# A change to a kernel

A Trainium2 kernel in raw Bass. Each change is traced through the code before it is run; then its result is given, and at the end why.

## The inputs

From the reference program:

~~~python
D_MODEL = 1024
BATCH = 1
SEQ = 256
DEPTH = 2
EPS = 1e-6
HEAD_DIM = 64
Q_BLOCK = 128
LRU_WIDTH = 512
LRU_BLOCKS = 8
LRU_BLOCK = LRU_WIDTH // LRU_BLOCKS
CONV_WIDTH = 4
LRU_C = 8.0
NSA_HEADS = 8
NSA_KV_GROUPS = 2
NSA_HPG = NSA_HEADS // NSA_KV_GROUPS
CMP_LEN = 32
CMP_STRIDE = 16
CMP_HIDDEN = 128
SLC_LEN = 64
SLC_TOPN = 8
WIN = 512
FORCE_SCORE = 1e4
DSA_HEADS = 16
DSA_KV_HEADS = 2
DSA_HPG = DSA_HEADS // DSA_KV_HEADS
IDX_HEADS = 8
IDX_DIM = 64
IDX_TOPK_MAX = 256
D_FF = -(-8 * D_MODEL // (3 * 256)) * 256
NSA_Q = NSA_HEADS * HEAD_DIM
NSA_KV = NSA_KV_GROUPS * HEAD_DIM
IN0_SIZES = (LRU_WIDTH, LRU_WIDTH, NSA_Q, NSA_KV, NSA_KV, NSA_KV, NSA_KV, NSA_KV, NSA_KV, NSA_HEADS * 3)
IN0 = sum(IN0_SIZES)
MIX0 = LRU_WIDTH + NSA_Q
IN1_SIZES = (DSA_HEADS * HEAD_DIM, DSA_KV_HEADS * HEAD_DIM, DSA_KV_HEADS * HEAD_DIM, IDX_HEADS * IDX_DIM, IDX_DIM, IDX_HEADS)
IN1 = sum(IN1_SIZES)
MIX1 = DSA_HEADS * HEAD_DIM
CTX_LEN = 256
GRID_W = 64
SGU_HEADS = 4
def setup_inputs(seed=0):
    out = dict(first_inputs(seed))
    for name, value in second_inputs(seed + 1).items():
        if name != "x":
            out[name + "_2"] = value
    return out
def setup_inputs(seed=0):
    import zlib
    import numpy as np
    out = dict(_drawn_inputs(seed))
    spreads = {}
    factors = {'l0_norm_mix': 3.662,
     'l0_norm_ffn': 3.116,
     'l0_mod_b': 3.351,
     'l0_conv_b': 5.316,
     'l0_lru_ba': 8.0,
     'l0_lru_bx': 8.0,
     'l0_cmp_pe_k': 6.521,
     'l0_cmp_w1_k': 2.673,
     'l1_norm_mix': 3.104,
     'l1_norm_ffn': 3.239,
     'l1_mod_b': 3.961,
     'ctx_2': 3.563,
     'b_ada_2': 4.067,
     'sgu_norm_2': 8.0,
     'b_sgu_2': 8.0,
     'q_lora_norm_2': 8.0,
     'kv_lora_norm_2': 8.0,
     'q_norm_2': 8.0,
     'k_norm_2': 8.0}
    for name, (base, spread) in spreads.items():
        noise = np.random.default_rng([zlib.crc32(name.encode()), seed]).standard_normal(out[name].shape)
        drawn = base * np.exp(spread * noise) if base else spread * noise
        out[name] = __import__('jax').numpy.asarray(drawn.astype(out[name].dtype))
    for name, factor in factors.items():
        out[name] = (out[name] * factor).astype(out[name].dtype)
    return out
~~~

## The kernel

This version passes the check below. Parts that the changes do not touch are left out, as marked.

~~~python
from contextlib import ExitStack
import numpy as np
import concourse.bass as bass
from concourse import mybir
F32 = mybir.dt.float32
ACT = mybir.ActivationFunctionType
ALU = mybir.AluOpType
X = mybir.AxisListType.X
P = 128
D = 1024
DC = D // P
T = 256
NT = T // P
F = 2816
FC = F // P
EPS = 1e-6
HD = 64
TAKEN = -3e38
NEG = -1e30
FLOOR = -1e20
LRU = 512
LC = LRU // P
CMP_LEN, CMP_STRIDE = 32, 16
NBLK = (T - CMP_LEN) // CMP_STRIDE + 1
TOPK = min(256, T // 4)
IDX_HEADS = 8
NE, CAP, DE = 16, 2 * T // 16, 512
GE = P // CAP
NG = NE // GE
MH, NOPE, ROPE = 4, 128, 64
QKD = NOPE + ROPE
SLOTS = 6
SLOT = 4096
C_DFTN, C_DFTD = 0, 1024
C_CMP = C_DFTD + 256
C_CAUSAL = C_CMP + NT * 256
C_IDENT = C_CAUSAL + P
C_IOTA = C_IDENT + P
C_ROPE = C_IOTA + CAP
C_END = C_ROPE + 2 * T + P
VEC_NAMES = [
# ... lines 42 to 46 left out
VEC_ROWS = {"l0_mod_b": 48, "l1_mod_b": 48, "l0_norm_mix": 8, "l0_norm_ffn": 8, "l1_norm_mix": 8,
# ... lines 48 to 50 left out
HEAD_VECS = {"q_nope": ("q_norm_2", 0, NOPE), "q_rope": ("q_norm_2", NOPE, ROPE),
             "k_nope": ("k_norm_2", 0, NOPE), "k_rope": ("k_norm_2", NOPE, ROPE)}
def ffn_pieces(layer, extra):
    out, extra = [], list(extra)
    steps = -(-F // 512)
    per = -(-len(extra) // steps)
    for s in range(steps):
        out += [("wg", layer, s), ("wu", layer, s), ("wd", layer, s)]
        out += extra[:per]
        del extra[:per]
    return out
def ada_after(extra):
    out, step = {}, -1
    for key in ffn_pieces(0, extra):
        step += key[0] == "wg"
        if key[0] == "ada":
            f = min(4 * step + 3, FC - 1)
            out[f] = out.get(f, 0) + 1
    return out
def ada(matrix, first=0, end=12):
    return [("ada", matrix, s) for s in range(first, end)]
ADA_AT = {
    "start": ada(0, 0, 4),
    "lru": ada(0, 4, 8),
    "attention0": ada(0, 8, 12) + ada(1, 0, 4),
    "ffn0": ada(1, 4, 12) + ada(2, 0, 4),
    "norm1": ada(2, 4, 5),
    "attention1": ada(2, 5, 12) + ada(3, 0, 1),
    "ffn1": ada(3, 1, 12),
}
def weight_pieces():
# ... lines 82 to 98 left out
def program(nc, A):
    ctx = ExitStack()
    with ctx:
        def sb(name, cols):
            return ctx.enter_context(nc.sbuf_tensor(name, [P, cols], F32))
        def sem(name):
            return ctx.enter_context(nc.semaphore(name))
# ... lines 106 to 117 left out
        SCR = 19456
        scr = sb("scr", SCR)
        banks = [ctx.enter_context(nc.psum_tensor(f"bank{i}", [P, 512], F32)) for i in range(8)]
        def v3(t, o, a, b):
            return t[:, o:o + a * b].rearrange("p (a b) -> p a b", a=a)
# ... lines 123 to 137 left out
        def vec(name, c=0, n=1):
            return vecs[:, vcol[name] + c:vcol[name] + c + n]
        MODO = [0, 48, 96, 192]
        def mod(matrix, seg, c, n=1, cond=0):
            if matrix < 2:
                o = MODO[matrix] + seg * 8 + c
                return mods[:, o:o + n]
            o = MODO[matrix] + (seg * 8 + c) * 2 + cond
            return mods[:, o:o + 2 * n - 1:2] if n > 1 else mods[:, o:o + 1]
        def ac(i, c=0, n=1):
            return acol[:, i * 8 + c:i * 8 + c + n]
# ... lines 149 to 153 left out
        def dmas_of(key):
            if key[0] == "out" and key[1:] == (0, 1) or key[0] == "out" and key[1] == 1:
                return 2
            if key[0] == "moe" and key[2] == 2:
                return GE
            return n_dma.get(key[0], 1)
# ... lines 160 to 163 left out
        def slot(k):
            return ring[:, (k % SLOTS) * SLOT:(k % SLOTS + 1) * SLOT]
# ... lines 166 to 170 left out
        pe_to_dve, dve_read = sem("pe_to_dve"), sem("dve_read")
        pe_to_act, act_read = sem("pe_to_act"), sem("act_read")
        pe_phase, act_phase, dve_phase = sem("pe_phase"), sem("act_phase"), sem("dve_phase")
        dve_chain, act_chain = sem("dve_chain"), sem("act_chain")
# ... lines 175 to 180 left out
        ada_rows, ada_copied = sem("ada_rows"), sem("ada_copied")
        ada_cols, ada_read = sem("ada_cols"), sem("ada_read")
        gu_ready, silu_ready, act_ready = sem("gate_up_ready"), sem("silu_ready"), sem("act_ready")
        acc_ready = sem("acc_ready")
        scores_ready, negmax_ready, exp_done = sem("scores_ready"), sem("negmax_ready"), sem("exp_done")
        probs_ready, turned, turned_copied = sem("probs_ready"), sem("turned"), sem("turned_copied")
        index_added = sem("index_added")
        xs_ready, gu_done, hid_silu, hid_ready = sem("xs_ready"), sem("gu_done"), sem("hid_silu"), sem("hid_ready")
        hid_turned, hid_copied, y_ready, y_read = sem("hid_turned"), sem("hid_copied"), sem("y_ready"), sem("y_read")
        class Arena:
            def __init__(self, at=0):
                self.at = at
            def take(self, *shape):
                n = 1
                for s in shape:
                    n *= s
                ap = scr[:, self.at:self.at + n]
                self.at += n
                assert self.at <= SCR, self.at
                if len(shape) == 2:
                    ap = ap.rearrange("p (a b) -> p a b", a=shape[0])
                elif len(shape) == 3:
                    ap = ap.rearrange("p (a b c) -> p a b c", a=shape[0], b=shape[1])
                return ap
# ... lines 205 to 301 left out
        def source(key):
            kind = key[0]
            def cols(w, o, n):
                return [((0, P), (0, DC * n), w[:, o:o + n].rearrange("(c p) n -> p c n", p=P))]
            if kind == "ada":
                m, s = key[1:]
                w = A[f"l{m}_mod_w"] if m < 2 else A["w_ada_2"][m - 2]
# ... lines 309 to 355 left out
        def moe_source(layer, kind, group, s, j):
            name = ("w_gate_2", "w_up_2", "w_down_2")[kind]
            w = A[name][layer].rearrange("(g e) (s p) n -> g e s p n", e=GE, p=P)
            if kind < 2:
                return w[group, j, 2 * s:2 * s + 2].rearrange("s p n -> p s n")
            return w[group, j, s]
        @block.sync
        def _(sp):
# ... lines 364 to 377 left out
            for n, (a, first, m) in HEAD_VECS.items():
                o = vcol[n] - 2 * P
                for copy in range(P // m):
                    sp.dma_start(vec_rows[o:o + 2, 2, copy * m:(copy + 1) * m], A[a][:, first:first + m])\
                        .then_inc(loads, 16)
            for i, n in enumerate(("l0_cmp_pe_k", "l0_cmp_pe_v")):
# ... lines 384 to 389 left out
            def load_rows(layer):
                sp.dma_start(sgu_gain, A["sgu_norm_2"][layer:layer + 1, :].to_broadcast([P, 256]))\
                    .then_inc(row_loads, 16)
                for h in range(MH):
                    lo = h % 2 * HD
                    sp.dma_start(sgu_bias[lo:lo + HD, h // 2, :],
                                 A["b_sgu_2"][layer, h:h + 1, :].to_broadcast([HD, P])).then_inc(row_loads, 16)
# ... lines 397 to 417 left out
                    if len(src.shape) == 3:
                        dst = dst.rearrange("p (a b) -> p a b", a=src.shape[1])
                    sp.dma_start(dst, src).then_inc(slot_loaded[k % SLOTS], 16)
                k += 1
                if key == ("mla", 0) \
                        and ("mla", 0) not in pieces[:k - 1]:
                    sp.wait_ge(ada_cols, 48)
                    for l in range(2):
                        sp.dma_start(v3(wrt, l * P, DC, NE),
                                     A["w_router_2"][l].rearrange("(c p) n -> p c n", p=P))\
                            .then_inc(row_loads, 16)
                    load_rows(0)
                if key == ("mla", 1) and pieces[k - 3][0] == "moe":
                    sp.wait_ge(slots_released, k - 2)
                    load_rows(1)
            sp.wait_ge(out_copied, DC // 2)
            sp.dma_start(A["out"][0].rearrange("(t p) d -> p t d", p=P), tok_in[:, :, :]).then_inc(stored, 16)
            sp.wait_ge(stored, 16)
        N_LOADS = 16 * (1 + sum(len(n) for n in VEC_NAMES) + 6 + 4 + 2 + 1)
        LAYERS = 2
        def nsa_units():
            return [(qt, c, g) for qt in range(NT) for c in range(4) for g in range(2)]
        def dsa_units():
            return [(qt, cp, g) for qt in range(NT) for cp in range(4) for g in range(2)]
        def mla_units():
            return [(qt, h) for qt in range(NT) for h in range(MH)]
        @block.tensor
        def _(pe):
            n = {"dve": 0, "act": 0, "columns_read": 0, "piece": 0, "phase": 0, "ln": 0, "unit": 0, "ada": 0, "gu": 0,
                 "squares": 0, "h": 0, "turned": 0, "from_act": 0, "from_dve": 0}
            ada_log = []
            owed = []
            def mm(out, lhsT, rhs, start=True, stop=True, signal=None):
                ins = nc.tensor.matmul(out, lhsT, rhs, start=start, stop=stop, skip_group_check=True)
                if signal is not None:
                    ins.then_inc(signal, 1)
                elif owed:
                    owed.pop(0)
                    ins.then_inc(slots_released, 1)
                return ins
            def turn(out, in_, signal=None):
                k = in_.shape[0]
                ins = nc.tensor.transpose(out, in_, ident[0:k, 0:k])
                if signal is not None:
                    ins.then_inc(signal, 1)
                return ins
            def barrier():
                n["phase"] += 1
                pe.drain().then_inc(pe_phase, 1)
                pe.wait_ge(act_phase, n["phase"])
                pe.wait_ge(dve_phase, n["phase"])
            def from_dve():
                n["from_dve"] += 1
                pe.wait_ge(dve_made_for_pe, n["from_dve"])
            def from_act():
                n["from_act"] += 1
                pe.wait_ge(act_made_for_pe, n["from_act"])
            def bank_for_dve():
                k = n["dve"]
                n["dve"] += 1
                if k >= 2:
                    pe.wait_ge(dve_read, k - 1)
                return banks[k % 2]
            def bank_for_act():
                k = n["act"]
                n["act"] += 1
                if k >= 2:
                    pe.wait_ge(act_read, k - 1)
                if n["turned"] > n["columns_read"]:
                    pe.wait_ge(ada_read, n["turned"])
                    n["columns_read"] = n["turned"]
                return banks[2 + k % 2]
            def use(key):
                k = n["piece"]
                assert pieces[k] == key, (pieces[k], key)
                n["piece"] += 1
                pe.wait_ge(slot_loaded[k % SLOTS], landed[k])
                return slot(k)
            def release():
                owed.append(1)
            def settle():
                while owed:
                    owed.pop(0)
                    pe.drain().then_inc(slots_released, 1)
            def norm(sq, modulated=True):
                b = bank_for_dve()
                for c in range(DC):
                    n["squares"] += 1
                    pe.wait_ge(squares_ready, n["squares"])
                    mm(b[:, 0:T], ones[:, :], sq[:, c, :], start=(c == 0), stop=(c == DC - 1),
                       signal=pe_to_dve if c == DC - 1 else None)
                if modulated:
                    n["h"] += 1
            def wait_h(c):
                pe.wait_ge(h_ready, (n["h"] - 1) * DC + c + 1)
            def to_T(out, w, o, m, h=hT, signal=None):
                for c in range(DC):
                    mm(out, w[:, c, o:o + m], h[:, c, :], start=(c == 0), stop=(c == DC - 1),
                       signal=signal if c == DC - 1 else None)
            def to_tok(out, w, o, m, t, h=hT, signal=None):
                for c in range(DC):
                    mm(out, h[:, c, t * P:(t + 1) * P], w[:, c, o:o + m], start=(c == 0),
                       stop=(c == DC - 1), signal=signal if c == DC - 1 else None)
            def ada_columns():
                k = n["ada"] - 1
                matrix, s = ada_log[-1]
                lo, m = (0, 1) if matrix < 2 else (1, 2)
                pe.wait_ge(ada_copied, k + 1)
                if k >= 1:
                    pe.wait_ge(ada_read, k)
                for j in range(4):
                    mm(banks[3][:, j * m:(j + 1) * m], brow[:, (k % 2) * 512 + j * P:(k % 2) * 512 + (j + 1) * P],
                       selector[:, lo:lo + m], signal=ada_cols if j == 3 else None)
            def ada_pieces(keys, turn_last=True):
                for key in keys:
                    w = use(key).rearrange("p (c n) -> p c n", c=DC)
                    k = n["ada"]
                    if k >= 1:
                        pe.wait_ge(ada_copied, k)
                    for c in range(DC):
                        j = c % 4
                        mm(banks[2][32 * j:32 * j + 32, :], csil[:, c, :], w[:, c, :], start=(c < 4),
                           stop=(c >= 4), signal=ada_rows if c == DC - 1 else None)
                    release()
                    if n["ada"] > n["turned"]:
                        ada_columns()
                        n["turned"] += 1
                    n["ada"] += 1
                    ada_log.append(key[1:])
                if turn_last and n["ada"] > n["turned"]:
                    ada_columns()
                    n["turned"] += 1
            def accumulate(out_bank0, lhs, rhs, first, last):
                for c in range(DC):
                    b = banks[out_bank0 + c // 2]
                    mm(b[:, (c % 2) * T:(c % 2 + 1) * T], lhs[:, c * P:(c + 1) * P], rhs,
                       start=first and c % 2 == 0, stop=last,
                       signal=acc_ready if last and c == DC - 1 else None)
            def mixed():
                pe.wait_ge(dve_read, n["dve"])
                pe.wait_ge(exp_done, n["unit"])
                pe.wait_ge(turned_copied, n["unit"])
            def out_proj(keys, y):
                for half, key in enumerate(keys):
                    w = use(key).rearrange("p (c n) -> p c n", c=4)
                    for k in range(4):
                        accumulate(4, w[:, k, :], y[:, half * 4 + k, :], half == 0 and k == 0,
                                   half == 1 and k == 3)
                    release()
            def ffn(layer, extra):
                keys = ffn_pieces(layer, extra)
                steps = -(-F // 512)
                def down(f, wdp, k, rel):
                    pe.wait_ge(act_ready, f_base + f + 1)
                    accumulate(4, wdp[:, k, :], actT[:, f % 4, :], f == 0, f == FC - 1)
                    if rel:
                        release()
                f_base = n["gu"]
                at = 0
                for s in range(steps):
                    nf = min(4, FC - 4 * s)
                    wg = use(("wg", layer, s))[:, 0:DC * nf * P].rearrange("p (c n) -> p c n", c=DC)
                    wu = use(("wu", layer, s))[:, 0:DC * nf * P].rearrange("p (c n) -> p c n", c=DC)
                    for k in range(nf):
                        f = 4 * s + k
                        b = banks[(f_base + f) % 2]
                        if f >= 2:
                            pe.wait_ge(act_ready, f_base + f - 1)
                        elif f == 0:
                            pe.wait_ge(dve_read, n["dve"])
                        for c in range(DC):
                            if f == 0:
                                wait_h(c)
                            mm(b[:, 0:T], wg[:, c, k * P:(k + 1) * P], hT[:, c, :], start=(c == 0),
                               stop=(c == DC - 1))
                        for c in range(DC):
                            mm(b[:, T:2 * T], wu[:, c, k * P:(k + 1) * P], hT[:, c, :],
                               start=(c == 0), stop=(c == DC - 1),
                               signal=gu_ready if c == DC - 1 else None)
                        if k > 0:
                            if k == 1:
                                wd = use(("wd", layer, s))[:, 0:nf * D].rearrange("p (c n) -> p c n", c=nf)
                            down(f - 1, wd, k - 1, False)
                    release()
                    release()
                    down(4 * s + nf - 1, wd, nf - 1, True)
                    at += 3
                    mods_ = []
                    while at < len(keys) and keys[at][0] == "ada":
                        mods_.append(keys[at])
                        at += 1
                    ada_pieces(mods_, s == steps - 1)
                n["gu"] += FC
                settle()
            def attention(N, S, V, n_blocks, pt_, pr_, fill=()):
                u0 = n["unit"]
                for i in range(N + 2):
                    if i < N:
                        u = u0 + i
                        if u >= 2:
                            pe.wait_ge(exp_done, u - 1)
                        S(i, banks[4 + u % 2])
                    if 1 <= i <= N:
                        u = u0 + i - 1
                        pe.wait_ge(probs_ready, u + 1)
                        if u >= 2:
                            pe.wait_ge(turned_copied, u - 1)
                        nb = n_blocks(i - 1)
                        for b in range(nb):
                            turn(banks[6 + u % 2][:, b * P:(b + 1) * P],
                                 pr_[:, u % 2, b * P:(b + 1) * P], turned if b == nb - 1 else None)
                    if i >= 2:
                        u = u0 + i - 2
                        pe.wait_ge(turned_copied, u + 1)
                        V(i - 2, pt_[:, u % 2, :])
                    if fill and i % 2 == 1 and i // 2 < len(fill):
                        ada_pieces([fill[i // 2]], i // 2 == len(fill) - 1)
                n["unit"] += N
            pe.wait_ge(loads, N_LOADS)
            from_dve()
            b = bank_for_dve()
            for t in range(3):
                rows = third_rows if t == 2 else sum(VEC_ROWS[m] for m in VEC_NAMES[t])
                turn(b[:, t * P:t * P + rows], vec_rows[0:rows, t, :])
            for i in range(2):
                turn(b[:, 384 + i * 32:416 + i * 32], pe_rows[:, i * P:(i + 1) * P],
                     pe_to_dve if i == 1 else None)
            for src in (tok_in, tok_in2):
                for c in range(DC):
                    b = bank_for_dve() if c % 2 == 0 else b
                    for t in range(NT):
                        turn(b[:, (c % 2) * T + t * P:(c % 2) * T + (t + 1) * P],
                             src[:, t, c * P:(c + 1) * P], pe_to_dve if c % 2 and t == 1 else None)
            from_act()
            ada_pieces(ADA_AT["start"])
            norm(hT)
            w = use(("in0", 1)).rearrange("p (c n) -> p c n", c=DC)
            for c in range(DC):
                wait_h(c)
            for m in range(LC):
                b = bank_for_dve()
                to_T(b[:, 0:T], w, m * P, P, signal=pe_to_dve)
            release()
# ... lines 661 to 746 left out
            def S(i, b):
                qt, c, g = units[i]
                nk, lo = (qt + 1) * P, g * HD
                for s, kk in enumerate((ks0, kw0)):
                    mm(b[:, s * nk:(s + 1) * nk], q0[lo:lo + HD, c, qt * P:(qt + 1) * P],
                       kk[lo:lo + HD, 0:nk], start=(s == 0), stop=False)
                for s in range(2):
                    mm(b[:, (s + 1) * nk - P:(s + 1) * nk], ident, causal, start=False, stop=True,
                       signal=scores_ready if s else None)
            def V(i, ptu):
                qt, c, g = units[i]
                lo, nb = g * HD, qt + 1
                if g == 0:
                    bank[0] = bank_for_dve()
                o = bank[0][lo:lo + HD, 0:P]
                h = 4 * g + c
                mm(o, vc[32 * c:32 * c + NBLK, g, :],
                   pcT[32 * c:32 * c + NBLK, g, qt * P:(qt + 1) * P], start=True, stop=False)
                for s, vt in enumerate((vs0, vw0)):
                    for k in range(nb):
                        last = s == 1 and k == nb - 1
                        mm(o, vt[:, k, lo:lo + HD], ptu[:, (s * nb + k) * P:(s * nb + k + 1) * P],
                           start=False, stop=last, signal=pe_to_dve if last and g else None)
            ada_pieces(ADA_AT["lru"])
            attention(len(units), S, V, lambda i: 2 * (units[i][0] + 1), pt, pr, ADA_AT["attention0"])
# ... lines 772 to 820 left out
            def S1(i, b):
                qt, cp, g = units1[i]
                nk, lo = (qt + 1) * P, g * HD
                if cp == 0 and g == 0:
                    from_dve()
                for s in range(2):
                    mm(b[:, s * nk:(s + 1) * nk], q1[lo:lo + HD, 2 * cp + s, qt * P:(qt + 1) * P],
                       k1[lo:lo + HD, 0:nk], start=(s == 0), stop=False)
                for s in range(2):
                    mm(b[:, s * nk:(s + 1) * nk], ident, sel[:, qt, 0:nk], start=False, stop=True,
                       signal=scores_ready if s else None)
            def V1(i, ptu):
                qt, cp, g = units1[i]
                nb, lo = qt + 1, g * HD
                if g == 0:
                    bank[0] = bank_for_dve()
                b = bank[0]
                for s in range(2):
                    for k in range(nb):
                        last = k == nb - 1
                        mm(b[lo:lo + HD, s * P:(s + 1) * P], v1[:, k, lo:lo + HD],
                           ptu[:, (s * nb + k) * P:(s * nb + k + 1) * P], start=(k == 0), stop=last,
                           signal=pe_to_dve if last and s and g else None)
            attention(len(units1), S1, V1, lambda i: 2 * (units1[i][0] + 1), pt1, pr1, ADA_AT["attention1"])
            mixed()
# ... lines 846 to 850 left out
            def mixers(layer, stream):
# ... lines 852 to 916 left out
                def head_sums(plain, rotated):
                    for g in range(2):
                        b = bank_for_dve()
                        for c in range(2):
                            mm(b[:, c * T:(c + 1) * T], ones[:, :], plain[:, g, c, :], start=True, stop=False)
                            mm(b[:, c * T:(c + 1) * T], ones[g * HD:(g + 1) * HD, :],
                               rotated(c)[g * HD:(g + 1) * HD, :], start=False, stop=True,
                               signal=pe_to_dve if c else None)
# ... lines 925 to 962 left out
                def S2(i, b):
                    qt, h = units2[i]
                    c, lo = h // 2, h % 2 * HD
                    mm(b[:, 0:nk], qTn[:, h, qt * P:(qt + 1) * P], kTn[:, h, 0:nk], start=True, stop=False)
                    mm(b[:, 0:nk], qTr[lo:lo + HD, c, qt * P:(qt + 1) * P], kTr[lo:lo + HD, c, 0:nk],
                       start=False, stop=True, signal=scores_ready)
                def V2(i, ptu):
                    qt, h = units2[i]
                    b = bank_for_dve()
                    nb = nk // P
                    for k in range(nb):
                        mm(b[:, 0:P], vv[:, k, h * P:(h + 1) * P], ptu[:, k * P:(k + 1) * P],
                           start=(k == 0), stop=(k == nb - 1), signal=pe_to_dve if k == nb - 1 else None)
                from_dve()
                release()
# ... lines 978 to 1022 left out
            def experts(layer, streams):
                k0 = n["piece"]
                ns = len(streams)
                assert pieces[k0][0] == "moe"
# ... lines 1027 to 1030 left out
                with pe.Fori(0, NG) as g:
                    def piece(m):
                        k = k0 + m
                        pe.wait_ge(slot_loaded[k % SLOTS], g * gain[k % SLOTS] + landed[k])
                        return slot(k)
                    pe.wait_ge(xs_ready, g + (base + 1))
                    for kind in range(2):
                        for s4 in range(4):
                            w = piece(kind * 4 + s4).rearrange("p (e s n) -> p e s n", e=GE, s=2)
                            for c2 in range(2):
                                c = 2 * s4 + c2
# ... lines 1042 to 1059 left out
                    for f in range(4):
                        w = piece(8 + f).rearrange("p (e n) -> p e n", e=GE)
                        for i, s in enumerate(streams):
                            if f == 0:
# ... lines 1064 to 1074 left out
                    pe.drain().then_inc(y_ready, 1)
                n["piece"] += per * NG
                barrier()
                for s in streams:
# ... lines 1079 to 1095 left out
        def _(act):
            n = {"act": 0, "phase": 0, "ln": 0, "chain": 0, "gu": 0, "unit": 0, "from_dve": 0,
                 "x": 0, "xn": 0, "ada": 0, "from_pe": 0}
            def barrier():
                n["phase"] += 1
                act.drain().then_inc(act_phase, 1)
                act.wait_ge(pe_phase, n["phase"])
                act.wait_ge(dve_phase, n["phase"])
            def link(ins):
                n["chain"] += 1
                ins.then_inc(act_chain, 1)
                act.wait_ge(act_chain, n["chain"])
            def job():
                k = n["act"]
                n["act"] += 1
                act.wait_ge(pe_to_act, k + 1)
                return banks[2 + k % 2]
            def from_dve():
                n["from_dve"] += 1
                act.wait_ge(dve_made_for_act, n["from_dve"])
            def norm(src, dst, xn_, B, std_, sq, chunks=True, scale=None):
                k = n["ln"]
                n["ln"] += 1
                for c in range(DC):
                    if chunks:
# ... lines 1121 to 1124 left out
                nc.scalar.activation(std_, std_, ACT.Sqrt).then_inc(std_ready, 1)
                for c in range(DC if B else 0):
                    n["xn"] += 1
                    act.wait_ge(xn_ready, n["xn"])
                    nc.scalar.activation(dst[:, c, :], xn_[:, c, :], ACT.Identity, bias=B(c),
                                         scale=scale(c) if scale else 1.0).then_inc(h_ready, 1)
            def ada_pieces(count):
                for _ in range(count):
                    k = n["ada"]
                    n["ada"] += 1
                    act.wait_ge(ada_rows, k + 1)
                    if k >= 2:
                        act.wait_ge(ada_cols, k - 1)
                    nc.scalar.copy(brow[:, (k % 2) * 512:(k % 2 + 1) * 512], banks[2][:, :])\
                        .then_inc(ada_copied, 1)
            def ffn(extra):
                at = ada_after(extra)
                for f in range(FC):
                    k = n["gu"]
                    n["gu"] += 1
                    act.wait_ge(gu_ready, k + 1)
                    if f >= 2:
                        act.wait_ge(act_ready, k - 1)
                    nc.scalar.activation(sil[:, k % 2, :], banks[k % 2][:, 0:T], ACT.Silu)\
                        .then_inc(silu_ready, 1)
                    ada_pieces(at.get(f, 0))
            def attention(N, segs, pr_, pt_, scale, nb_of, sums, negs, fill=0):
                u0 = n["unit"]
                for i in range(N + 1):
                    if i < N:
                        u = u0 + i
                        nb = nb_of(i)
                        nk = nb * P // segs
                        act.wait_ge(negmax_ready, u + 1)
                        for s in range(segs):
                            ins = nc.scalar.activation(
                                pr_[:, u % 2, s * nk:(s + 1) * nk], banks[4 + u % 2][:, s * nk:(s + 1) * nk],
                                ACT.Exp, bias=negs[:, (u % 2) * 2 + s:(u % 2) * 2 + s + 1], scale=scale,
                                accum_out=sums[:, (u % 2) * 2 + s:(u % 2) * 2 + s + 1])
                        ins.then_inc(exp_done, 1)
                    if i >= 1:
                        u = u0 + i - 1
                        nb = nb_of(i - 1)
                        act.wait_ge(turned, u + 1)
                        nc.scalar.copy(pt_[:, u % 2, 0:nb * P], banks[6 + u % 2][:, 0:nb * P])\
                            .then_inc(turned_copied, 1)
                    if i % 2 == 1 and i // 2 < fill:
                        ada_pieces(1)
                n["unit"] += N
            negs, sums = small[:, 84:88], small[:, 88:92]
            from_dve()
            for i, name in enumerate(("c", "c_2", "c_ctx_2")):
                ins = nc.scalar.activation(csil[:, :, i], vec(name, 0, 8), ACT.Silu)
            ins.then_inc(act_made_for_pe, 1)
            link(nc.scalar.activation(lam[:, 0:4], vec("l0_lru_lambda", 0, 4), ACT.Abs))
            link(nc.scalar.activation(lam[:, 4:8], lam[:, 0:4], ACT.Exp, scale=-1.0))
            nc.scalar.activation(lam[:, 8:12], lam[:, 4:8], ACT.Ln, bias=1.0).then_inc(act_made_for_dve, 1)
            ada_pieces(len(ADA_AT["start"]))
            from_dve()
            norm(xT, hT, xn, lambda c: mod(0, 0, c), std, hT, False)
            for m in range(LC):
                b = job()
                nc.scalar.activation(gg[:, m, :], b[:, 0:T], ACT.Gelu_apprx_tanh).then_inc(act_read, 1)
            for m in range(4):
                b = job()
                nc.scalar.copy(q0[:, m, :], b[:, 0:T]).then_inc(act_read, 1)
            b = job()
            nc.scalar.copy(ks0, b[:, 0:T]).then_inc(act_read, 1)
            b = job()
            nc.scalar.copy(vs0, b[:, 0:T].rearrange("p (a b) -> p a b", a=2)).then_inc(act_read, 1)
            b = job()
            nc.scalar.copy(kw0, b[:, 0:T]).then_inc(act_read, 1)
            b = job()
            nc.scalar.copy(vw0, b[:, 0:T].rearrange("p (a b) -> p a b", a=2)).then_inc(act_read, 1)
            b = job()
            nc.scalar.activation(gts.rearrange("p t h k -> p (t h k)"), b[:, 0:48], ACT.Sigmoid)\
                .then_inc(act_read, 1)
            for m in range(LC):
                b = job()
                nc.scalar.activation(rr[:, m, :], b[:, 0:T], ACT.Sigmoid, bias=vec("l0_lru_ba", m))
                nc.scalar.activation(ii[:, m, :], b[:, T:2 * T], ACT.Sigmoid, bias=vec("l0_lru_bx", m))\
                    .then_inc(act_read, 1)
            act.wait_ge(act_read, n["act"])
            for m in range(LC):
                nc.scalar.activation(aa[:, m, :], rr[:, m, :], ACT.Exp, scale=lam[:, 12 + m:13 + m])
# ... lines 1210 to 1213 left out
            for g, b in enumerate((g1, g2)):
                for kv in range(2):
                    ins = nc.scalar.activation(h1[:, kv, g, 0:NBLK], b[:, kv * 16:kv * 16 + NBLK],
                                               ACT.Gelu_apprx_tanh)
                    if kv:
                        ins.then_inc(act_read, 1)
            act.drain().then_inc(act_made_for_pe, 1)
            from_dve()
# ... lines 1222 to 1233 left out
            for m in range(1, 8, 2):
                b = job()
                nc.scalar.copy(q1[:, m, :], b[:, 0:T]).then_inc(act_read, 1)
            b = job()
            nc.scalar.copy(k1, b[:, 0:T]).then_inc(act_read, 1)
            for m in (1, 3):
                b = job()
                nc.scalar.copy(qi[:, m, :], b[:, 0:T]).then_inc(act_read, 1)
            barrier()
            for t in range(NT):
                for m in range(4):
# ... lines 1245 to 1248 left out
                    nc.scalar.activation(rel[:, k % 2, :], b[:, :], ACT.Relu, scale=HD ** -0.5)\
                        .then_inc(act_read, 1)
                    act.drain().then_inc(act_made_for_dve, 1)
            units1 = dsa_units()
# ... lines 1253 to 1257 left out
            def mixers(layer, stream):
# ... lines 1259 to 1261 left out
                def from_pe():
                    n["from_pe"] += 1
                    act.wait_ge(pe_made_for_act, n["from_pe"])
# ... lines 1265 to 1275 left out
                if full_:
                    b = job()
                    nc.scalar.activation(uT, b[:, :].rearrange("p (c t) -> p c t", c=2),
                                         ACT.Gelu_apprx_tanh).then_inc(act_read, 1)
                    b = job()
                    nc.scalar.activation(vg, b[:, :].rearrange("p (c t) -> p c t", c=2),
                                         ACT.Gelu_apprx_tanh).then_inc(act_read, 1)
                    act.wait_ge(act_read, n["act"])
                    for t in range(NT):
                        nc.scalar.activation(qsq[:, 0, t, :], vg[:, t, :], ACT.Square,
# ... lines 1286 to 1292 left out
                for t in range(NT):
                    b = job()
                    nc.scalar.copy(vv[:, 2 * stream + t, :], b[:, :]).then_inc(act_read, 1)
                if full_:
                    from_pe()
# ... lines 1298 to 1302 left out
                    nc.scalar.activation(qrsq, b, ACT.Square)
                    nc.scalar.copy(qraw, b).then_inc(act_read, 1)
                    act.drain().then_inc(act_made_for_pe, 1)
                from_dve()
# ... lines 1307 to 1316 left out
            def route(layer, stream):
# ... lines 1318 to 1322 left out
                for t in range(NT):
                    for half in range(2):
                        b = job()
                        nc.scalar.copy(xtok[:, t, half * 512:(half + 1) * 512], b[:, :]).then_inc(act_read, 1)
                act.drain().then_inc(act_made_for_pe, 1)
                from_dve()
                nc.scalar.activation(small[:, 128:128 + NT * NE], small[:, 128:128 + NT * NE], ACT.Exp)\
                    .then_inc(act_made_for_dve, 1)
                for c in range(1, DC, 2):
                    b = job()
                    nc.scalar.activation(xsT[stream][:, c, :], b[:, :], ACT.Identity, scale=ac(8, c),
                                         bias=mod(2 + layer, 3, c, 1, cond)).then_inc(act_read, 1)
                barrier()
            def experts(layer, streams):
# ... lines 1337 to 1339 left out
                with act.Fori(0, NG) as g:
                    for i, s in enumerate(streams):
                        ins = nc.scalar.copy(xs[s], xsT[s][:, :, bass.ts(g, P)])
                    ins.then_inc(xs_ready, 1)
                    act.wait_ge(gu_done, g + (base + 1))
# ... lines 1345 to 1347 left out
                    for i, s in enumerate(streams):
                        act.wait_ge(hid_turned, g * ns + (base_s + i + 1))
                        nc.scalar.copy(hidT[s], banks[2 * s][:, :].rearrange("p (a b) -> p a b", a=4))\
                            .then_inc(hid_copied, 1)
                barrier()
# ... lines 1353 to 1362 left out
        def _(dve):
            n = {"dve": 0, "phase": 0, "ln": 0, "chain": 0, "gu": 0, "unit": 0, "from_act": 0, "acc": 0,
                 "ada": 0, "index": 0, "from_pe": 0}
            def barrier():
                n["phase"] += 1
                dve.drain().then_inc(dve_phase, 1)
                dve.wait_ge(pe_phase, n["phase"])
                dve.wait_ge(act_phase, n["phase"])
            def link(ins):
                n["chain"] += 1
                ins.then_inc(dve_chain, 1)
                dve.wait_ge(dve_chain, n["chain"])
            def job():
                k = n["dve"]
                n["dve"] += 1
                dve.wait_ge(pe_to_dve, k + 1)
                return banks[k % 2]
            def from_act():
                n["from_act"] += 1
                dve.wait_ge(act_made_for_dve, n["from_act"])
            tt, ts_, stt = nc.vector.tensor_tensor, nc.vector.tensor_scalar, nc.vector.scalar_tensor_tensor
            def bc(ap, axis, shape):
                return ap.unsqueeze(axis).to_broadcast(shape)
            def norm(src, dst, xn_, std_, A_=None):
                k = n["ln"]
                n["ln"] += 1
                b = job()
                ts_(std_, b[:, 0:T], 1.0 / D, EPS, ALU.mult, ALU.add).then_inc(var_ready, 1)
                dve.wait_ge(std_ready, k + 1)
                nc.vector.reciprocal(std_, std_).then_inc(dve_read, 1)
                dve.wait_ge(dve_read, n["dve"])
                for c in range(DC):
                    if A_ is None:
                        ins = tt(xn_[:, c, :], src[:, c, :], std_, ALU.mult)
                    else:
                        ins = stt(xn_[:, c, :], src[:, c, :], A_(c), std_, ALU.mult, ALU.mult)
                    if dst is not None:
                        ins.then_inc(xn_ready, 1)
            def residual(dst, gate, normed=True):
                n["acc"] += 1
                dve.wait_ge(acc_ready, n["acc"])
                for c in range(DC):
                    ins = stt(dst[:, c, :], banks[4 + c // 2][:, (c % 2) * T:(c % 2 + 1) * T], gate(c),
                              dst[:, c, :], ALU.mult, ALU.add)
                    if normed:
                        ins.then_inc(x_ready, 1)
            def ada_pieces(keys):
                for _, matrix, s in keys:
                    n["ada"] += 1
                    dve.wait_ge(ada_cols, n["ada"])
                    if matrix < 2:
                        src, dst = banks[3][:, 0:4], mods[:, MODO[matrix] + 4 * s:MODO[matrix] + 4 * s + 4]
                        bias = vec(f"l{matrix}_mod_b", 4 * s, 4)
                    else:
                        src = banks[3][:, 0:8].rearrange("p (a b) -> p a b", b=2)
                        o = MODO[matrix] + 8 * s
                        dst = mods[:, o:o + 8].rearrange("p (a b) -> p a b", b=2)
                        bias = bc(vec("b_ada_2", (matrix - 2) * 48 + 4 * s, 4), 2, [P, 4, 2])
                    tt(dst, src, bias, ALU.add).then_inc(ada_read, 1)
                dve.wait_ge(ada_read, n["ada"])
            def scale_cols(i, matrix, seg, cond=0, gain=None):
                s = mod(matrix, seg, 0, 8, cond)
                if gain is None:
                    return ts_(ac(i, 0, 8), s, 1.0, None, ALU.add)
                return stt(ac(i, 0, 8), s, 1.0, vec(gain, 0, 8), ALU.add, ALU.mult)
            def ffn(extra):
                at, done = ada_after(extra), 0
                for f in range(FC):
                    k = n["gu"]
                    n["gu"] += 1
                    dve.wait_ge(silu_ready, k + 1)
                    tt(actT[:, f % 4, :], sil[:, k % 2, :], banks[k % 2][:, T:2 * T], ALU.mult)\
                        .then_inc(act_ready, 1)
                    if f in at:
                        upto = done + at[f]
                        end = upto if f == FC - 1 else upto - 1
                        ada_pieces(extra[n_ada[0]:end])
                        n_ada[0] = end
                        done = upto
                n_ada[0] = 0
            n_ada = [0]
            def attention(N, segs, pr_, scale, nb_of, sums, negs, gate, V, every, fill=()):
                u0 = n["unit"]
                rs = small[:, 94:98]
                for i in range(N + 2):
                    if i < N:
                        u = u0 + i
                        nk = nb_of(i) * P // segs
                        dve.wait_ge(scores_ready, u + 1)
                        ng = negs[:, (u % 2) * 2:(u % 2) * 2 + segs]
                        link(nc.vector.tensor_reduce(
                            ng, banks[4 + u % 2][:, 0:segs * nk].rearrange("p (s k) -> p s k", s=segs),
                            X, ALU.max))
                        ts_(ng, ng, FLOOR, -scale, ALU.max, ALU.mult).then_inc(negmax_ready, 1)
                    if 1 <= i <= N:
                        u = u0 + i - 1
                        nk = nb_of(i - 1) * P // segs
                        dve.wait_ge(exp_done, u + 1)
                        sm = sums[:, (u % 2) * 2:(u % 2) * 2 + segs]
                        r = rs[:, (u % 2) * 2:(u % 2) * 2 + segs]
                        link(ts_(r, sm, 1e-30, None, ALU.max))
                        link(nc.vector.reciprocal(r, r))
                        if gate is not None:
                            link(tt(r, r, gate(i - 1), ALU.mult))
                        for s in range(segs):
                            p_ = pr_[:, u % 2, s * nk:(s + 1) * nk]
                            ins = ts_(p_, p_, r[:, s:s + 1], None, ALU.mult)
                        ins.then_inc(probs_ready, 1)
                    if i >= 2 and (i - 2) % every == every - 1:
                        b = job()
                        V(i - 2, b)
                    if fill and i % 2 == 1 and 1 <= i // 2 < len(fill):
                        ada_pieces([fill[i // 2 - 1]])
                        if i // 2 == len(fill) - 1:
                            ada_pieces([fill[-1]])
                n["unit"] += N
            negs, sums = small[:, 84:88], small[:, 88:92]
            nc.vector.memset(csil_[:, :], 0.0)
            nc.vector.memset(ones[:, :], 1.0).then_inc(dve_made_for_pe, 1)
            dve.wait_ge(loads, N_LOADS)
            nc.vector.tensor_reduce(selector[:, 0:3], ident.rearrange("p (j i) -> p i j", j=4)[:, 0:3, :],
                                    X, ALU.add)
            b = job()
            for t in range(3):
                rows = third_rows if t == 2 else sum(VEC_ROWS[m] for m in VEC_NAMES[t])
                nc.vector.tensor_copy(vecs[:, t * P:t * P + rows], b[:, t * P:t * P + rows])
            nc.vector.tensor_copy(peT, b[:, 384:448]).then_inc(dve_read, 1)
            dve.drain().then_inc(dve_made_for_act, 1)
            for dst in (xT, cT):
                for c in range(0, DC, 2):
                    b = job()
                    nc.vector.tensor_copy(dst[:, c:c + 2, :], b[:, :].rearrange("p (a b) -> p a b", a=2))\
                        .then_inc(dve_read, 1)
            from_act()
            link(ts_(lam[:, 12:16], vec("l0_lru_lambda", 0, 4), -1.0, 0.0, ALU.mult, ALU.max))
            e_, l_, s_ = lam[:, 4:8], lam[:, 8:12], lam[:, 12:16]
            w1, w2, w3 = small[:, 100:104], small[:, 104:108], small[:, 108:112]
            link(ts_(w1, e_, 1.0, None, ALU.add))
            link(ts_(w1, w1, 1.0, None, ALU.subtract))
# ... lines 1502 to 1582 left out
            def V0(i, b):
                qt, c, g = units[i]
                nc.vector.tensor_copy(yT[:, 4 + c, qt * P:(qt + 1) * P], b[:, 0:P]).then_inc(dve_read, 1)
            def gate0(i):
                qt, c, g = units[i]
                return gts[:, qt, 4 * g + c, 1:3]
# ... lines 1589 to 1641 left out
            def V1(i, b):
                qt, cp, g = units1[i]
                nc.vector.tensor_copy(yT[:, 2 * cp:2 * cp + 2, qt * P:(qt + 1) * P],
                                      b[:, 0:2 * P].rearrange("p (s t) -> p s t", s=2)).then_inc(dve_read, 1)
# ... lines 1646 to 1769 left out
                def V2(i, b):
                    qt, h = units2[i]
                    nc.vector.tensor_copy(yT[:, 4 + h, qt * P:(qt + 1) * P], b[:, 0:P]).then_inc(dve_read, 1)
# ... lines 1773 to 1861 left out
INS = ["x", "c", "l0_norm_mix", "l0_norm_ffn", "l0_mod_w", "l0_mod_b", "l0_w_in", "l0_conv_w",
# ... lines 1863 to 1869 left out
def shape_tables():
# ... lines 1871 to 1884 left out
    for t in range(NT):
        seen = (blk[None, :] * CMP_STRIDE + CMP_LEN - 1 <= (t * P + q)[:, None]) & (blk[None, :] < NBLK)
        tab[:, C_CMP + t * 256:C_CMP + (t + 1) * 256] = np.tile(np.where(seen, 0.0, NEG), (1, 8))
# ... lines 1888 to 1900 left out
def kernel(**inputs):
# ... lines 1902 to 1905 left out
    for name in INS:
        a = np.ascontiguousarray(inputs[name])
        arrays[f"in_{name}"] = a
        aps[name] = nc.dram_tensor(f"in_{name}", a.shape, mybir.dt.from_np(a.dtype), kind="ExternalInput").ap()
    table = shape_tables()
    arrays["shape_tables"] = table
    aps["shape_tables"] = nc.dram_tensor("shape_tables", table.shape, F32, kind="ExternalInput").ap()
    aps["out"] = nc.dram_tensor("out", (1, T, D), F32, kind="ExternalOutput").ap()
# ... lines 1914 to 1917 left out
~~~

## The check

Each version is built for the chip and then run in the instruction-level simulator with its race detector on. The run must end, and the outputs must be finite and agree with the reference within bounds. A version can fail by a data race, a semaphore race, a deadlock, NaN or inf, wrong values, a read of memory that it has not written, or a refusal by the build. The simulator fills memory that was never written with NaN and refuses most reads of bytes that still belong to an earlier tile.

## Change 1, to the kernel above

~~~diff
--- before.py
+++ after.py
@@ -443,7 +443,7 @@
             return [(qt, h) for qt in range(NT) for h in range(MH)]
         @block.tensor
         def _(pe):
-            n = {"dve": 0, "act": 0, "columns_read": 0, "piece": 0, "phase": 0, "ln": 0, "unit": 0, "ada": 0, "gu": 0,
+            n = {"dve": 0, "act": 0, "columns_read": 0, "jobs_read": 0, "piece": 0, "phase": 0, "ln": 0, "unit": 0, "ada": 0, "gu": 0,
                  "squares": 0, "h": 0, "turned": 0, "from_act": 0, "from_dve": 0}
             ada_log = []
             owed = []
@@ -534,6 +534,9 @@
                     k = n["ada"]
                     if k >= 1:
                         pe.wait_ge(ada_copied, k)
+                    if n["act"] > n["jobs_read"]:
+                        pe.wait_ge(act_read, n["act"])
+                        n["jobs_read"] = n["act"]
                     for c in range(DC):
                         j = c % 4
                         mm(banks[2][32 * j:32 * j + 32, :], csil[:, c, :], w[:, c, :], start=(c < 4),
@@ -552,7 +555,7 @@
                     b = banks[out_bank0 + c // 2]
                     mm(b[:, (c % 2) * T:(c % 2 + 1) * T], lhs[:, c * P:(c + 1) * P], rhs,
                        start=first and c % 2 == 0, stop=last,
-                       signal=acc_ready if last and c == DC - 1 else None)
+                       signal=acc_ready if last and c % 2 else None)
             def mixed():
                 pe.wait_ge(dve_read, n["dve"])
                 pe.wait_ge(exp_done, n["unit"])
@@ -611,25 +614,25 @@
                 settle()
             def attention(N, S, V, n_blocks, pt_, pr_, fill=()):
                 u0 = n["unit"]
-                for i in range(N + 2):
+                for i in range(N + 3):
                     if i < N:
                         u = u0 + i
                         if u >= 2:
                             pe.wait_ge(exp_done, u - 1)
                         S(i, banks[4 + u % 2])
-                    if 1 <= i <= N:
-                        u = u0 + i - 1
+                    if 2 <= i < N + 2:
+                        u = u0 + i - 2
                         pe.wait_ge(probs_ready, u + 1)
                         if u >= 2:
                             pe.wait_ge(turned_copied, u - 1)
-                        nb = n_blocks(i - 1)
+                        nb = n_blocks(i - 2)
                         for b in range(nb):
                             turn(banks[6 + u % 2][:, b * P:(b + 1) * P],
                                  pr_[:, u % 2, b * P:(b + 1) * P], turned if b == nb - 1 else None)
-                    if i >= 2:
-                        u = u0 + i - 2
+                    if i >= 3:
+                        u = u0 + i - 3
                         pe.wait_ge(turned_copied, u + 1)
-                        V(i - 2, pt_[:, u % 2, :])
+                        V(i - 3, pt_[:, u % 2, :])
                     if fill and i % 2 == 1 and i // 2 < len(fill):
                         ada_pieces([fill[i // 2]], i // 2 == len(fill) - 1)
                 n["unit"] += N
@@ -1150,7 +1153,13 @@
                     ada_pieces(at.get(f, 0))
             def attention(N, segs, pr_, pt_, scale, nb_of, sums, negs, fill=0):
                 u0 = n["unit"]
-                for i in range(N + 1):
+                for i in range(N + 2):
+                    if i >= 2:
+                        u = u0 + i - 2
+                        nb = nb_of(i - 2)
+                        act.wait_ge(turned, u + 1)
+                        nc.scalar.copy(pt_[:, u % 2, 0:nb * P], banks[6 + u % 2][:, 0:nb * P])\
+                            .then_inc(turned_copied, 1)
                     if i < N:
                         u = u0 + i
                         nb = nb_of(i)
@@ -1162,12 +1171,6 @@
                                 ACT.Exp, bias=negs[:, (u % 2) * 2 + s:(u % 2) * 2 + s + 1], scale=scale,
                                 accum_out=sums[:, (u % 2) * 2 + s:(u % 2) * 2 + s + 1])
                         ins.then_inc(exp_done, 1)
-                    if i >= 1:
-                        u = u0 + i - 1
-                        nb = nb_of(i - 1)
-                        act.wait_ge(turned, u + 1)
-                        nc.scalar.copy(pt_[:, u % 2, 0:nb * P], banks[6 + u % 2][:, 0:nb * P])\
-                            .then_inc(turned_copied, 1)
                     if i % 2 == 1 and i // 2 < fill:
                         ada_pieces(1)
                 n["unit"] += N
@@ -1399,9 +1402,10 @@
                     if dst is not None:
                         ins.then_inc(xn_ready, 1)
             def residual(dst, gate, normed=True):
-                n["acc"] += 1
-                dve.wait_ge(acc_ready, n["acc"])
                 for c in range(DC):
+                    if c % 2 == 0:
+                        n["acc"] += 1
+                        dve.wait_ge(acc_ready, n["acc"])
                     ins = stt(dst[:, c, :], banks[4 + c // 2][:, (c % 2) * T:(c % 2 + 1) * T], gate(c),
                               dst[:, c, :], ALU.mult, ALU.add)
                     if normed:
@@ -1444,7 +1448,7 @@
             def attention(N, segs, pr_, scale, nb_of, sums, negs, gate, V, every, fill=()):
                 u0 = n["unit"]
                 rs = small[:, 94:98]
-                for i in range(N + 2):
+                for i in range(N + 3):
                     if i < N:
                         u = u0 + i
                         nk = nb_of(i) * P // segs
@@ -1468,9 +1472,9 @@
                             p_ = pr_[:, u % 2, s * nk:(s + 1) * nk]
                             ins = ts_(p_, p_, r[:, s:s + 1], None, ALU.mult)
                         ins.then_inc(probs_ready, 1)
-                    if i >= 2 and (i - 2) % every == every - 1:
+                    if i >= 3 and (i - 3) % every == every - 1:
                         b = job()
-                        V(i - 2, b)
+                        V(i - 3, b)
                     if fill and i % 2 == 1 and 1 <= i // 2 < len(fill):
                         ada_pieces([fill[i // 2 - 1]])
                         if i // 2 == len(fill) - 1:
~~~

### Trace

1. The hunks, in order.
 - PE counters: new key `"jobs_read"`.
 - PE `ada_pieces`: new wait on `act_read` before the row matmuls into banks[2].
 - `accumulate`: `acc_ready` is raised on every odd `c` of the last call (4 increments instead of 1, banks 4 to 7).
 - PE `attention`: `N + 3` trips; transpose of unit i-2 into banks 6/7, V of unit i-3 into banks 0/1.
 - ACT `attention`: `N + 2` trips; the copy from banks 6/7 into `pt_` is for unit i-2 and precedes exp of unit i.
 - DVE `residual`: one wait on `acc_ready` per pair of chunks.
 - DVE `attention`: `N + 3` trips, V read of unit i-3.

2. New name. `n["jobs_read"]` starts at 0 in the PE's own dictionary and is set to `n["act"]` after the wait. `act_read` rises by one per ACT job and is never cleared in the printed lines, so `act_read >= n["act"]` means every bank handed out so far has been read. At "start" `n["act"]` is 0 and the wait is skipped.

3. Can that wait deadlock? It would if ACT stood in `ada_pieces` before a job that the PE issued before the same piece. For "lru" the PE call stands directly before `attention`. The ACT jobs g1/g2 end in `act.drain().then_inc(act_made_for_pe, 1)`, and the compressed V `vc` is used by V. ACT's own call for "lru" is left out. Were it ahead of g1/g2, a PE that consumes h1 before "lru" would already have hung in the passing version. In attention0 the first trip with a fill finds `n["act"] == n["jobs_read"]`, because "lru" has four pieces and set it. The ffn functions ask for no ACT banks. At attention1 the jobs, the Relu ones included, precede attention in ACT's printed order. The "norm1" placement is left out.

4. `accumulate` and `residual`. On the last call c=0..7 write banks 4,4,5,5,6,6,7,7, with increments at c=1,3,5,7. DVE waits for 4r+1 before chunks 0 and 1, then 4r+2, 4r+3, 4r+4. The Trainium skill's TensorE page says matmuls start and complete in program order, so the increment at c=1 covers both halves of bank 4 and all earlier k. DVE then reads bank 4 while the PE writes bank 5: different banks, no collision. For the next residual the count starts at 4(r+1)+1, as `n["acc"]` has risen by four. Any other reader of `acc_ready` would be in unseen lines; the printed ones have only `residual`.

5. Does the earlier `x_ready` expose a buffer? ACT may now write squares while the PE runs the last matmuls of c=2..7. Those read `wdp` and `actT` in the ffn, or `w` and `y` in `out_proj`. The printed ACT call passes `hT` as `sq`. In `ffn` the last gate and up matmuls on `hT` are issued before the final `down`, so they have completed by its first signal. The later calls' `sq` arguments are left out; the normalised chunks themselves wait for the PE's sum, which comes after all of accumulate.

6. `owed`. A signalled `mm` pops nothing, so a last accumulate now has four unsignalled matmuls instead of seven. At the end of `ffn` two releases (`wg`, `wu`) are pending; c=0 and c=2 pop both. The `wd` release is left to later matmuls or `settle()`. Count holds.

7. Attention, first trips with u0=0, N=16.
 - PE i=0: S(0) to bank 4. i=1: S(1) to bank 5, then the fill.
 - PE i=2: S(2) waits `exp_done >= 1`, then transpose 0 waits `probs_ready >= 1`.
 - PE i=3: S(3) waits `exp_done >= 2`, transpose 1, V(0) waits `turned_copied >= 1`.
 - ACT i=0: exp 0. i=1: exp 1. i=2: copy 0 after `turned >= 1`, then exp 2.
 - DVE i=1: max 1, normalise 0. i=2: max 2, normalise 1. i=3: max 3, normalise 2, V of unit 0 (not taken for `every` 2).
 Transpose 0 needs normalise 0, which needs exp 0 and max 1, which needs S(1). All are earlier.

8. Is `pr_` overwritten too soon? Exp of unit u writes slot u%2, last used by unit u-2. The transpose of u-2 is now a trip later on the PE, so the old ACT order would have raised this. The moved copy waits `turned >= u-1` before exp u on the same engine, so transpose u-2 has completed. Its probabilities came after DVE's read of the same `sums` slot, so `sums` is closed by the same wait. `negs` slot u%2 is rewritten by DVE in trip u, after trip u-1 waited `exp_done >= u-1`.

9. `pt_` and banks 6/7. Copy u overwrites slot u%2, read by V(u-2). V(u-2) is in PE trip u+1, transpose u in trip u+2, and copy u waits `turned >= u+1`; in-order completion closes it. Transpose u waits `turned_copied >= u-1`, so its bank has been read by copy u-2.

10. Middle trip i=9, as a cycle test. PE: S(9) needs exp 7; transpose 7 needs normalise 7 (DVE trip 8); V(6) needs copy 6 (ACT trip 8). ACT trip 8: copy 6 needs transpose 6 (PE trip 8), exp 8 needs max 8 (DVE trip 8). DVE trip 8 ends in V of unit 5, from PE trip 8. Every arrow points to an earlier trip or an earlier place in the same trip.

11. Fills. Both printed lists have 8 keys; PE trips 1,3..15. At trip 15 the PE also turns the last columns, needing `ada_copied` from ACT trip 15. That trip needs transpose 13 (PE trip 15, earlier) and max 15 after S(15). DVE reaches it once V(11) is read in trip 14. DVE then takes the last two pieces in trip 15. Trips 16 to 18 have i//2 of 8 or 9, so no extra piece on any engine.

12. Last trips. PE i=16,17 transpose 14,15; i=18 runs V(15). ACT's range ends at i=17 with copy 15. DVE's (18-3)%2 = 1 reads the last V. With N=8 and no fill, the MLA units end likewise at i=10. `n["unit"]` adds N everywhere, and `mixed()` still waits for N more copies and exps.

13. Bank sharing. Banks 4/5 pass from PE to DVE to ACT by `scores_ready`, `negmax_ready`, `exp_done`; banks 0/1 by `pe_to_dve` and `dve_read`; banks 2/3 gain the wait of step 3. No pair is left unordered in the printed lines.

14. The riskiest access is exp of unit u into the `pr_` slot that a later transpose now reads; the moved `act.wait_ge(turned, u + 1)` closes it. The remaining risk is in unseen lines: other `acc_ready` users, the `sq` buffers, and the ACT ada positions. The forecast is a pass.

Verdict before the run: it passes the check (chance of passing: 88 in 100).

### Result

The version passed the check.

## Why change 1 passed

A near version failed with a data race:

~~~text
PsumBankConflict: PSUM bank conflict (core 0): Activation READ(bank2) and the earlier PE WRITE(bank2) both use PSUM bank 2, partitions 0-31, and nothing orders them: the earlier instruction is PE instruction #1804 and engine Activation is only synchronized with PE instructions through #1793.
Prior Instruction I-2879 :  PE Matmult wait:S[ada_copied]>=29 out=[dt.float32@bank2_set:[[512, 32], [1, 512]]] in=[dt.float32@ring_set+4096:[[24576, 128], [1, 512]], dt.float32@csil_set:[[256, 128], [1, 32]]] start_tensor_calc=True stop_tensor_calc=False tile_size=(128, 32) tile_position=(0, 0) 
[cut]
~~~

From that version to this one:

~~~diff
--- before.py
+++ after.py
@@ -444,5 +444,5 @@
         @block.tensor
         def _(pe):
-            n = {"dve": 0, "act": 0, "columns_read": 0, "piece": 0, "phase": 0, "ln": 0, "unit": 0, "ada": 0, "gu": 0,
+            n = {"dve": 0, "act": 0, "columns_read": 0, "jobs_read": 0, "piece": 0, "phase": 0, "ln": 0, "unit": 0, "ada": 0, "gu": 0,
                  "squares": 0, "h": 0, "turned": 0, "from_act": 0, "from_dve": 0}
             ada_log = []
@@ -535,4 +535,7 @@
                     if k >= 1:
                         pe.wait_ge(ada_copied, k)
+                    if n["act"] > n["jobs_read"]:
+                        pe.wait_ge(act_read, n["act"])
+                        n["jobs_read"] = n["act"]
                     for c in range(DC):
                         j = c % 4
~~~

The easiest place to break is bank 2. `bank_for_act` hands it out (`banks[2 + k % 2]`) and PE `ada_pieces` writes modulation rows into it. The wait `pe.wait_ge(ada_copied, k)` covers ACT only up to its copy of the earlier rows, not ACT's job reads issued after that copy.

The message's `S[ada_copied]>=29` marks k = 29. The lists before "attention1" hold 4 + 4 + 8 + 12 + 1 = 29 pieces, so this is its first fill, on trip 1. The message does not name the ACT read; likely it is a Relu job, which ACT issues before attention.

In the kernel before the change, trip 1 first turned unit 0 behind `pe.wait_ge(probs_ready, u + 1)`. That needs exp 0, which follows those jobs on ACT, a strict FIFO per the Trainium skill's PSUM page. Change 1 moves that turn to trip 2, so trip 1 loses this cover. `pe.wait_ge(act_read, n["act"])` replaces it, and the near version lacks exactly that.

The rule comes from the message and the PSUM page: two engines must not touch one bank and quadrant unordered. The page gives wrong data and `PSUM_COLLISION` on a chip; a row write before the read would also replace the job's data. Chip behaviour here is not run.

The trace in hindsight. The forecast was right. Steps 7 to 12 decided it by running the shifted pipeline, and step 13 ("banks 2/3 gain the wait of step 3") names the closing line. Step 8's aside that the old ACT order would have raised the `pr_` overwrite is false for the old loop as printed: its copy of unit u-2 stood in trip u-1, so it already waited for that transpose before exp u, and only a copy of unit i-2 placed after exp i would race. 

The trace was incomplete: step 3 tested the new wait only for deadlock and never asked what it replaces, namely trip 1's old `probs_ready` wait. Step 14 ranked the `pr_` slot as riskiest instead of bank 2.

Steps 3 and 5 rested on left-out lines: ACT's "lru" and "norm1" positions and the later `sq` arguments. Steps 4 and 14 added unseen `acc_ready` users. The pass settles these doubts for the simulator.

To carry over. When a pipelined step moves to a later trip, list the waits that leave with it and check what else in the old trip they ordered, here the fill's write to a PSUM bank shared with earlier ACT jobs.
